# A change to a kernel

A Trainium2 kernel in Tile for eight cores. Each change is traced through the code before it is run; then its result is given, and at the end why.

## The inputs

From the reference program:

~~~python
D_MODEL = 1024
BATCH = 1
SEQ = 512
DEPTH = 1
CHUNK = 64
ATT_HEADS = 8
ATT_KV_HEADS = 2
HEAD_DIM = 64
WINDOW = 128
WIN_CHUNKS = WINDOW // CHUNK
ATT_WIDTH = ATT_HEADS * HEAD_DIM
KV_WIDTH = ATT_KV_HEADS * HEAD_DIM
SSD_INNER = D_MODEL
SSD_HEAD_DIM = 64
SSD_HEADS = SSD_INNER // SSD_HEAD_DIM
SSD_GROUPS = 2
SSD_STATE = 64
CONV_WIDTH = 4
SSD_CONV_DIM = SSD_INNER + 2 * SSD_GROUPS * SSD_STATE
DT_MIN = 0.001
DT_MAX = 0.1
N_EXPERT_GROUPS = 4
EXPERTS_PER_GROUP = 8
N_EXPERTS = N_EXPERT_GROUPS * EXPERTS_PER_GROUP
TOP_K_INNER = 2
D_FF_EXPERT = 256
PLE_DIM = 256
LN_EPS = 1e-5
RMS_EPS = 1e-5
DN_ALPHA = (2 * DEPTH) ** 0.25
DN_BETA = (8 * DEPTH) ** -0.25
NEG_INF = -1e30
IN_PROJ_DIM = ATT_WIDTH + 2 * KV_WIDTH + SSD_INNER + SSD_CONV_DIM + SSD_HEADS + 2 * D_MODEL
kernel_name = 'hybrid_swa_ssd_hmoe_deepnorm'
~~~

The reference program's inputs, by name, type and shape, before any split over the cores:

~~~text
x: bfloat16 [1, 512, 1024]
p: bfloat16 [1, 1, 512, 256]
ln0_w: bfloat16 [1024]
ln0_b: bfloat16 [1024]
w_in: bfloat16 [1, 1024, 5136]
b_gate: bfloat16 [1, 2, 1024]
conv_w: bfloat16 [1, 4, 1280]
conv_b: bfloat16 [1, 1280]
dt_bias: bfloat16 [1, 16]
a_log: bfloat16 [1, 16]
d_skip: bfloat16 [1, 16]
ssd_norm_w: bfloat16 [1, 1024]
sinks: bfloat16 [1, 8]
w_out_attn: bfloat16 [1, 512, 1024]
w_out_ssd: bfloat16 [1, 1024, 1024]
w_out: bfloat16 [1, 1024, 1024]
ln1_w: bfloat16 [1, 1024]
ln1_b: bfloat16 [1, 1024]
w_router_group: bfloat16 [1, 1024, 4]
b_router_group: bfloat16 [1, 4]
w_router_expert: bfloat16 [1, 1024, 32]
b_router_expert: bfloat16 [1, 32]
w_exp_gate: bfloat16 [1, 4, 8, 1024, 256]
w_exp_up: bfloat16 [1, 4, 8, 1024, 256]
w_exp_down: bfloat16 [1, 4, 8, 256, 1024]
w_ple: bfloat16 [1, 256, 1024]
w_ple_gate: bfloat16 [1, 1024, 1024]
b_ple_gate: bfloat16 [1, 1024]
ln2_w: bfloat16 [1, 1024]
ln2_b: bfloat16 [1, 1024]
~~~

## The kernel

This version passes the check below. Parts that the changes do not touch are left out, as marked.

~~~python
import numpy as np
import ml_dtypes
from concourse import mybir
import concourse.bass as bass
BF = mybir.dt.bfloat16
F32 = mybir.dt.float32
AF = mybir.ActivationFunctionType
OP = mybir.AluOpType
AX = mybir.AxisListType
C8 = ("core_a", "core_b", "hbm")
GROUPS = [list(range(8))]
ALPHA = 2.0 ** 0.25
NEG = -1e30
CAP = 64
def input_shard_spec():
    exp = (None, ("core_a", "core_b"), "hbm", None, None)
    return {
        "p": (None, None, C8, None),
        "b_gate": (None, None, C8),
        "dt_bias": (None, C8),
        "a_log": (None, C8),
        "d_skip": (None, C8),
        "sinks": (None, C8),
        "w_exp_gate": exp,
        "w_exp_up": exp,
        "w_exp_down": exp,
    }
def _consts():
    i = np.arange(128)
    ident = np.eye(128, dtype=np.float32)
    ustrict = (i[:, None] < i[None, :]).astype(np.float32)
    uincl = (i[:, None] <= i[None, :]).astype(np.float32)
    ones = np.ones((128, 384), np.float32)
    iota = np.broadcast_to(np.arange(CAP, dtype=np.float32), (128, CAP))
# ... lines 35 to 50 left out
def kernel(tc, ins, outs):
    E = mybir.EngineType
    with tc.manual_schedule(engines={E.Activation, E.PE, E.DVE, E.SP}):
        _body(tc, ins, outs)
def _body(tc, ins, outs):
# ... lines 56 to 62 left out
    wpool_cm = tc.tile_pool(name="w", bufs=1)
    p1_cm = tc.tile_pool(name="ps1", bufs=1, space=bass.MemoryType.PSUM)
    pp_cm = tc.tile_pool(name="ps", bufs=7, space=bass.MemoryType.PSUM)
    with wpool_cm as W, pp_cm as PP, p1_cm as P1:
        def ps(name, shape=(128, 512), dt=F32):
            return PP.tile(list(shape), dt, tag="ps", name=name)
        def ps1(name, shape=(128, 512), dt=F32):
            return P1.tile(list(shape), dt, tag="ps1", name=name)
# ... lines 71 to 74 left out
        def sb(name, shape, dt=BF):
            return W.tile(list(shape), dt, name=name, tag="t_" + share.get(name, name))
        xx = sb("xx", [128, 2, 4, 1024])
        x, xn = xx[:, 0], xx[:, 1]
        xv = ins["x"][0].rearrange("(b p) d -> p b d", p=128)
# ... lines 80 to 110 left out
        ident, uincl, ones_b = (cb[:, 128 * j:128 * (j + 1)] for j in range(3))
        ux = cb[:, 128:640]
        maskneg, ustr = cb[:, 640:768], cb[:, 768:896]
        iota = cb[:, 896:896 + CAP]
        sel = cb[:, 896 + CAP:896 + CAP + 256].rearrange("p (b t) -> p b t", b=4)
        identf, swapf = (cf[:, 128 * j:128 * (j + 1)] for j in range(2))
# ... lines 117 to 133 left out
        def big(out, in_, depth=3, after=None):
            i = nc.sync.dma_start(out=out, in_=in_)
            for j in ([flight[-depth]] if len(flight) >= depth else []) + ([after] if after is not None else []):
                tc.add_manual_dep(i.ins, j.ins.name, mybir.DependencyInfo(mybir.DependencyClass.Sync, mybir.DependencyReason.DATA), reason="bounded prefetch")
            flight.append(i)
# ... lines 139 to 151 left out
        xo = sb("xo", [128, 512])
# ... lines 153 to 161 left out
        wrb = sb("wrb", [128, 8, 36])
        gd(out=wrb[:, :, 0:4], in_=ins["w_router_group"][0].rearrange("(k p) c -> p k c", p=128))
        gd(out=wrb[:, :, 4:36], in_=ins["w_router_expert"][0].rearrange("(k p) c -> p k c", p=128))
        rb = sb("rb", [1, 36])
# ... lines 166 to 172 left out
        po = sb("po", [64, 256])
        gd(out=po[:], in_=ins["p"][0, 0])
        cn = sb("cn", [128, 8], F32)
# ... lines 176 to 179 left out
        xp = sb("xp", [128, 2, 516])
        nc.vector.memset(xp[:, :, 0:3], 0.0)
        def warm(name, n):
            pw_ = ps1("warm" + name)
            for _ in range(n):
                nc.tensor.matmul(pw_[:], one5[:, 0:128], one5[:], start=True, stop=True)
        def rstd_act(var_ap, out_ap, scale=1.0):
            nc.scalar.activation(out_ap, var_ap, AF.Ln, scale=scale, bias=cn[0:out_ap.shape[0], 0:1])
            nc.scalar.activation(out_ap, out_ap, AF.Exp, scale=-0.5)
# ... lines 189 to 193 left out
        vf = sb("vf", [128, 56], F32)
        def stats0(b):
            for c in range(2):
                nc.vector.bn_stats(st0[:, b, c, :], x[:, b, 512 * c:512 * c + 512])
            nc.vector.bn_aggr(mv0[:, b, :], st0[:, b].rearrange("p a c -> p (a c)"))
        warm("0", 8)
        pT = [ps("pT%d" % u, [128, 2, 512], BF) for u in range(4)]
        pva = ps1("pva", [128, 50], BF)
        def norm0(b):
            nc.vector.tensor_scalar(xn[:, b, :], x[:, b, :], mv0[:, b, 0:1], rs0[:, b:b + 1], OP.subtract, OP.mult)
        def trans0(b):
            for k in range(8):
                nc.tensor.transpose(pT[k // 2][:, k % 2, 128 * b:128 * b + 128], xn[:, b, 128 * k:128 * k + 128], ident)
# ... lines 207 to 215 left out
        stats0(3)
        nc.vector.tensor_copy(vf[:, 0:16], pva[:, 0:16])
        rstd_act(mv0[:, 3, 1:2], rs0[:, 3:4])
        nc.vector.tensor_scalar(mv0[:, 2, :], sa0[:], 1.0 / 1024, None, OP.mult)
# ... lines 220 to 227 left out
        trans0(2)
        for k in range(8):
            src = pT[k // 2][:, k % 2, :]
            if k in (0, 3, 6):
                nc.scalar.activation(hT[:, k, :], src, AF.Identity, scale=vf[:, k:k + 1], bias=vf[:, 8 + k:9 + k])
            else:
                nc.vector.tensor_scalar(hT[:, k, :], src, vf[:, k:k + 1], vf[:, 8 + k:9 + k], OP.mult, OP.add)
        nc.tensor.transpose(pva[:, 16:50], vr[:], ident[0:34, 0:34])
        nc.vector.tensor_copy(vf[:, 16:50], pva[:, 16:50])
        psr = ps1("psr", [128, 7])
        nc.tensor.matmul(psr[:], ones_b[0:1, :], srow[:, 0:7], start=True, stop=True)
        sv = sb("sv", [128, 8], F32)
        nc.vector.tensor_copy(sv[:, 0:2], psr[:, 0:2])
# ... lines 241 to 243 left out
        nc.vector.tensor_copy(sv[:, 6:7], psr[:, 6:7])
        def proj(name, w):
            pt = ps(name)
            for k in range(8):
                nc.tensor.matmul(pt[:], w[:, k, :], hT[:, k, :], start=(k == 0), stop=(k == 7))
            return pt
        pvd = ps("pvd", [128, 4, 66])
        for b in range(4):
            for k in range(8):
# ... lines 253 to 262 left out
        nc.scalar.activation(d2[:], d1[:], AF.Abs)
        nc.scalar.activation(d3[:], d2[:], AF.Exp, scale=-1.0)
        nc.scalar.activation(d2[:], d3[:], AF.Ln, bias=1.0)
        nc.scalar.preload_act_table_set("exp_and_others")
# ... lines 267 to 269 left out
        nc.vector.scalar_tensor_tensor(dtt[:], d1[:], 0.0, d2[:], OP.max, OP.add)
        nc.vector.scalar_tensor_tensor(dA[:], dtt[:], -1.0, sv[:, 2:4].unsqueeze(1).to_broadcast([128, 4, 2]), OP.mult, OP.mult)
        nc.vector.tensor_copy(dAb[:, 0], dA[:])
        nc.vector.tensor_tensor(dAb[:, 1], dA[:], dAb[:, 0], OP.subtract)
        qT = sb("qT", [64, 512])
        kT = sb("kT", [64, 512])
        nc.scalar.activation(qT[:], pqk[0:64, :], AF.Copy)
        nc.vector.tensor_copy(kT[:], pqk[64:128, :])
        px = proj("px", wx)
        nc.scalar.activation(xp[:, 0, 3:515], px[:], AF.Copy)
        pac = ps1("pac", [128, 4, 2])
        for i in range(2):
            nc.tensor.matmul(pac[:], uincl, dAb[:, i], start=(i == 0), stop=False, skip_group_check=True)
        for c in range(3):
            for i in range(2):
                nc.tensor.matmul(pac[:, c + 1:4, :], ones_b, dAb[:, i, c:c + 1, :].to_broadcast([128, 3 - c, 2]), start=False, stop=(c == 2 and i == 1), skip_group_check=True)
        nac = sb("nac", [128, 4, 2], F32)
        nc.vector.tensor_scalar(nac[:], pac[:], -1.0, None, OP.mult)
        prow = [ps("prow0"), ps("prow1")]
        rowm = sb("rowm", [128, 2, 4, 128], F32)
        LL = sb("LL", [128, 2, 1280])
        offs = [0, 512, 896, 1152]
        def prow_mm(h):
            for c in range(4):
                for i in range(2):
                    nc.tensor.matmul(prow[h][:, 128 * c:512], dAb[:, i, c, h:h + 1].to_broadcast([128, 128]), ux[:, 0:512 - 128 * c], start=(c == 0 and i == 0), stop=(c == 3 and i == 1), skip_group_check=True)
        def rowmask(h):
            nc.vector.tensor_tensor(rowm[:, h], prow[h][:].rearrange("p (b l) -> p b l", b=4), maskneg.unsqueeze(1).to_broadcast([128, 4, 128]), OP.add)
        def decay(h):
            for q in range(4):
                if q < 3:
                    nc.scalar.activation(LL[:, h, offs[q] + 128:offs[q] + 512 - 128 * q], prow[h][:, 128 * (q + 1):512], AF.Exp, bias=nac[:, q, h:h + 1])
                nc.scalar.activation(LL[:, h, offs[q]:offs[q] + 128], rowm[:, h, q, :], AF.Exp, bias=nac[:, q, h:h + 1])
        prow_mm(0)
        rowmask(0)
        decay(0)
        sc = sb("sc", [128, 4, 256], F32)
        nc.gpsimd.memset(sc[:, 0, 0:128], NEG)
        psc = [ps("psc0", [128, 2, 256]), ps("psc1", [128, 2, 256])]
        for i in range(4):
            k0 = max(0, 128 * (i - 1))
            c0 = 128 if i == 0 else 0
            nc.tensor.matmul(psc[i // 2][:, i % 2, c0:256], qT[:, 128 * i:128 * i + 128], kT[:, k0:128 * (i + 1)], start=True, stop=True)
        prow_mm(1)
        pbc = proj("pbc", wbc)
        nc.vector.scalar_tensor_tensor(sc[:, 0, 128:256], psc[0][:, 0, 128:256], 0.125, ab[:, 128:256], OP.mult, OP.add)
        nc.vector.scalar_tensor_tensor(sc[:, 1, :], psc[0][:, 1, :], 0.125, ab[:, 0:256], OP.mult, OP.add)
        nc.vector.scalar_tensor_tensor(sc[:, 2:4, :], psc[1][:], 0.125, ab[:, 0:256].unsqueeze(1).to_broadcast([128, 2, 256]), OP.mult, OP.add)
        rowmask(1)
        dg = sb("dg", [128, 2, 4, 128])
        for c in range(2):
            for j in range(4):
                nc.vector.tensor_scalar(dg[:, c, j, :], ident, vf[:, 16 + 4 * c + j:17 + 4 * c + j], None, OP.mult)
        mx = sb("mx", [128, 4], F32)
        nmx = sb("nmx", [128, 4], F32)
        es = sb("es", [128, 4], F32)
        sm = sb("sm", [128, 4], F32)
        nc.vector.tensor_reduce(mx[:], sc[:], AX.X, OP.max)
        nc.vector.tensor_scalar(nmx[:], mx[:], sv[:, 6:7], -1.0, OP.max, OP.mult)
        nc.vector.tensor_copy(xp[:, 1, 3:515], pbc[:])
        hbg = sb("hbg", [128, 2], F32)
        nc.vector.tensor_scalar(hbg[:], vf[:, 24:26], 0.5, None, OP.mult)
        nc.vector.tensor_scalar(dts[:], dtt[:], 0.0625, None, OP.mult)
        ddg = sb("ddg", [128, 128])
        nc.vector.tensor_scalar(ddg[:], ident, sv[:, 4:5], None, OP.mult)
        nc.scalar.activation(es[:], nmx[:], AF.Exp, bias=sv[:, 6:7])
        pe = sb("pe", [128, 4, 256])
        for i in range(4):
            nc.scalar.activation(pe[:, i, :], sc[:, i, :], AF.Exp, bias=nmx[:, i:i + 1], accum_out=sm[:, i:i + 1])
        pair_n = []
        def pair_stats(src, mv):
            st = sb("stp%d" % len(pair_n), [128, 12], F32)
            pair_n.append(1)
            nc.vector.bn_stats(st[:, 0:6], src)
            psw = ps1("psw%d" % len(pair_n), [128, 6])
            nc.tensor.matmul(psw[:], swapf, st[:, 0:6], start=True, stop=True)
            nc.vector.tensor_copy(st[:, 6:12], psw[:])
            nc.vector.bn_aggr(mv, st[:])
        def conv(name, c):
            pt = ps(name)
            for j in range(4):
                nc.tensor.matmul(pt[:], dg[:, c, j, :], xp[:, c, j:j + 512], start=(j == 0), stop=False)
            nc.tensor.matmul(pt[:], cbr[:, 128 * c:128 * c + 128], one5[0:1, :], start=False, stop=True)
            return pt
        pcx = conv("pcx", 0)
        pcb = conv("pcb", 1)
        pz = proj("pz", wz)
        xsT = sb("xsT", [128, 512])
        thx = sb("thx", [128, 512])
        Bt = sb("Bt", [64, 512])
        Ct = sb("Ct", [64, 512])
        thb = sb("thb", [128, 512])
        nc.scalar.activation(thx[:], pcx[:], AF.Tanh, scale=0.5)
        nc.vector.scalar_tensor_tensor(xsT[:], thx[:], 1.0, pcx[:], OP.add, OP.mult)
        nc.scalar.activation(thb[:], pcb[:], AF.Tanh, scale=0.5)
        nc.vector.scalar_tensor_tensor(Bt[:], thb[0:64, :], 1.0, pcb[0:64, :], OP.add, OP.mult)
        nc.vector.scalar_tensor_tensor(Ct[:], thb[64:128, :], 1.0, pcb[64:128, :], OP.add, OP.mult)
        decay(1)
        nc.vector.tensor_tensor(sm[:], sm[:], es[:], OP.add)
        nc.vector.reciprocal(es[:], sm[:])
        for i in range(4):
            nc.vector.tensor_scalar(pe[:, i, :], pe[:, i, :], es[:, i:i + 1], None, OP.mult)
        pxs = ps("pxs", [128, 4, 128], BF)
        for b in range(4):
            nc.tensor.transpose(pxs[:, b, :], xsT[:, 128 * b:128 * b + 128], ident)
        pg = [ps("pg0"), ps("pg1"), ps("pg2", [128, 256])]
        gap = [pg[0][:], pg[1][:, 0:384], pg[2][:], pg[1][:, 384:512]]
        for q in range(4):
            nc.tensor.matmul(gap[q], Bt[:, 128 * q:128 * q + 128], Ct[:, 128 * q:512], start=True, stop=True)
        pT2 = ps("pT2", [128, 8, 128], BF)
        for i in range(4):
            if i > 0:
                nc.tensor.transpose(pT2[:, 2 * i, :], pe[:, i, 0:128], ident)
            nc.tensor.transpose(pT2[:, 2 * i + 1, :], pe[:, i, 128:256], ident)
        xdt = sb("xdt", [128, 4, 2, 64])
        nc.vector.tensor_tensor(xdt[:], pxs[:].rearrange("p b (h e) -> p b h e", h=2), dts[:].unsqueeze(3).to_broadcast([128, 4, 2, 64]), OP.mult)
        MM = sb("MM", [128, 2, 1280])
        Gb = sb("Gb", [128, 1280])
# ... lines 388 to 403 left out
        pgt = [None, None]
        def gate_act(j):
            nc.scalar.activation(s1g[:, :, 64 * j:64 * j + 64], pgt[j][:].rearrange("p (s t) -> p s t", s=8), AF.Tanh, scale=0.5, bias=hbg[:, j:j + 1])
        pgt[0] = proj("pgt0", wg[:, 0])
        py = ps("py")
        nc.tensor.matmul(py[:], ddg[:], xsT[:], start=True, stop=False, skip_group_check=True)
        for q in range(4):
            n = 512 - 128 * q
            for h in range(2):
                nc.tensor.matmul(py[64 * h:64 * h + 64, 128 * q:512], xdt[:, q, h, :], MM[:, h, offs[q]:offs[q] + n], start=False, stop=(q == 3), skip_group_check=True)
        pat = ps("pat")
        for i in range(4):
            if i > 0:
                nc.tensor.matmul(pat[:, 128 * i:128 * i + 128], v[:, i - 1].rearrange("p u d -> p (u d)"), pTs[:, 2 * i, :], start=True, stop=False)
            nc.tensor.matmul(pat[:, 128 * i:128 * i + 128], v[:, i].rearrange("p u d -> p (u d)"), pTs[:, 2 * i + 1, :], start=(i == 0), stop=True)
        nc.vector.tensor_tensor(s1y[:], py[:].rearrange("p (s t) -> p s t", s=8), sz[:].rearrange("p (s t) -> p s t", s=8), OP.mult)
        nc.scalar.activation(s1t[:], pat[:].rearrange("p (s t) -> p s t", s=8), AF.Copy)
        pgt[1] = proj("pgt1", wg[:, 1])
        for j in range(2):
            gate_act(j)
        nc.scalar.preload_act_table_set("natural_log_exp_and_others")
        mvo = sb("mvo", [128, 2], F32)
        rso = sb("rso", [128, 1], F32)
        ho = sb("ho", [128, 512], F32)
        pair_stats(xo[:], mvo[:])
        nc.gpsimd.tensor_scalar(rso[:], mvo[:, 1:2], 1e-5, None, OP.add)
        nc.gpsimd.tensor_tensor(rso[:], rso[:], cn[:, 1:2], OP.pow)
        nc.vector.scalar_tensor_tensor(ho[:], xo[:], mvo[:, 0:1], rows["ln0_w"][:], OP.subtract, OP.mult)
        nc.vector.scalar_tensor_tensor(ho[:], ho[:], rso[:], rows["ln0_b"][:], OP.mult, OP.add)
        nc.gpsimd.tensor_scalar(ho[:], ho[:], ALPHA, None, OP.mult)
        wr = sb("wr", [128, 8, 36], F32)
        wrl = sb("wrl", [128, 8, 36], F32)
        nc.vector.tensor_copy(wr[:], wrb[:])
        nc.vector.tensor_tensor(wrl[:], wr[:], vf[:, 34:42].unsqueeze(2).to_broadcast([128, 8, 36]), OP.mult)
        onef = sb("onef", [128, 64], F32)
        nc.gpsimd.memset(onef[:], 1.0)
        rbf = sb("rbf", [1, 36], F32)
        nc.vector.tensor_copy(rbf[:], rb[:])
        with tc.collective(replica_groups=GROUPS, shared_outs=[r1g[:], r1t[:], r1y[:]], sems=3) as cc:
            e1 = []
            for n, (d_, s_) in enumerate(((r1y, s1y), (r1t, s1t), (r1g, s1g))):
                e1.append(cc.remote_dma_broadcast_einops(d_[:], s_[:], remote_sem=cc.sems[n], rearrange="R p S f -> S p R f"))
            for n, d_ in ((0, r1y), (1, r1t), (2, r1g)):
                cc.wait_inc(cc.sems[n], e1[n], acquire=[d_[:]])
        wpl = sb("wpl", [128, 2, 1024])
        big(wpl[:], ins["w_ple"][0].rearrange("(k p) c -> p k c", p=128), 2)
        weg = sb("weg", [128, 4, 8, 256])
        weu = sb("weu", [128, 4, 8, 256])
        for e in range(4):
            big(weg[:, e], ins["w_exp_gate"][0, 0, e].rearrange("(k p) f -> p k f", p=128), 2)
            big(weu[:, e], ins["w_exp_up"][0, 0, e].rearrange("(k p) f -> p k f", p=128), 2)
        wed = sb("wed", [128, 4, 2, 1024])
        for e in range(4):
            big(wed[:, e], ins["w_exp_down"][0, 0, e].rearrange("(k p) d -> p k d", p=128), 2)
        wpg = sb("wpg", [128, 8, 1024])
        wpv = ins["w_ple_gate"][0].rearrange("(k p) c -> p k c", p=128)
        for j in range(4):
            big(wpg[:, 2 * j:2 * j + 2], wpv[:, 2 * j:2 * j + 2], 2)
        pws = ps1("pws", [64, 2, 36])
        for k in range(8):
            nc.tensor.matmul(pws[:, 0, :], onef[:], wrl[:, k, :], start=(k == 0), stop=(k == 7))
        for k in range(8):
            nc.tensor.matmul(pws[:, 1, :], vf[:, 42 + k:43 + k].to_broadcast([128, 64]), wr[:, k, :], start=(k == 0), stop=False)
        nc.tensor.matmul(pws[:, 1, :], onef[0:1, :], rbf[:], start=False, stop=True)
        wsum = sb("wsum", [64, 2, 36], F32)
        nc.vector.tensor_copy(wsum[:], pws[:])
        pob = sb("pob", [128, 2, 64])
        ppo = ps1("ppo", [128, 2, 64], BF)
        for k in range(2):
            nc.tensor.transpose(ppo[:, k, :], po[:, 128 * k:128 * k + 128], ident[0:64, 0:64])
        nc.vector.tensor_copy(pob[:], ppo[:])
        sq = sb("sq", [128, 8, 64])
        nc.scalar.activation(sq[:], r1y[:], AF.Square)
        yw = sb("yw", [128, 8, 64])
        nc.vector.tensor_tensor(yw[:], r1y[:], vf[:, 26:34].unsqueeze(2).to_broadcast([128, 8, 64]), OP.mult)
        prs = ps("prs", [128, 2, 64])
        for g in range(2):
            for r in range(4):
                nc.tensor.matmul(prs[:, g, :], ones_b, sq[:, 4 * g + r, :], start=(r == 0), stop=(r == 3))
        rsn = sb("rsn", [128, 2, 64], F32)
        rstd_act(prs[:], rsn[:], scale=1.0 / 512)
        att = sb("att", [128, 4, 64])
        rpair = r1t[:].rearrange("p (r u) f -> p r u f", u=2)
        nc.vector.tensor_tensor(att[:], rpair[:, :, 0], rpair[:, :, 1], OP.add)
        yn = sb("yn", [128, 2, 4, 64])
        nc.vector.tensor_tensor(yn[:], yw[:].rearrange("p (g r) t -> p g r t", g=2), rsn[:].unsqueeze(2).to_broadcast([128, 2, 4, 64]), OP.mult)
        pya = ps("pya", [128, 8, 64])
        for j in range(8):
# ... lines 492 to 530 left out
        r2 = sb("r2", [128, 4, 1024])
# ... lines 532 to 535 left out
        with tc.collective(replica_groups=GROUPS, shared_outs=[r2[:], r2m[:], r2w[:]], sems=4) as cc:
            AGP = dict(repeat="R (a b) f -> S (R a) b f", sizes={"b": 4})
            def send_h(c):
                return cc.remote_dma_broadcast_einops(r2[:, :, 512 * c:512 * c + 512], s2[64 * c:64 * c + 64, :], remote_sem=cc.sems[c], **AGP)
            lg = sb("lg", [64, 36], F32)
# ... lines 541 to 568 left out
            cc.wait_inc(cc.sems[2], im, acquire=[r2m[:]])
            cc.wait_inc(cc.sems[0], i0, acquire=[r2[:, :, 0:512]])
            cc.wait_inc(cc.sems[1], i1, acquire=[r2[:, :, 512:1024]])
            cc.wait_inc(cc.sems[3], iw, acquire=[r2w[:]])
        nc.gpsimd.tensor_scalar(h1[:], h1c[:], rs1[:], None, OP.mult)
        nc.gpsimd.tensor_tensor(h1[:], h1[:], rows["ln1_b"][:], OP.add)
        warm("2", 5)
        h1b = sb("h1b", [128, 4, 128])
        phb = ps("phb", [128, 4, 128], BF)
        for k in range(4):
            nc.tensor.transpose(phb[:, k, :], s2[:, 128 * k:128 * k + 128], ident)
        nc.scalar.activation(h1b[:], phb[:], AF.Copy)
        pu = sb("pu", [128, 512])
        ppl = ps1("ppl")
        for k in range(2):
            for c in range(2):
                nc.tensor.matmul(ppl[64 * c:64 * c + 64, :], pob[:, k, :], wpl[:, k, 512 * c:512 * c + 512], start=(k == 0), stop=(k == 1), skip_group_check=True)
        nc.vector.tensor_scalar(pu[:], ppl[:], 0.5, None, OP.mult)
        mk = sb("mk", [128, 4, 4])
        nc.vector.tensor_copy(mk[:], r2m[:, :, bass.ds(pid * 4, 4)])
        ppos = ps("ppos", [128, 4, 4])
        nc.tensor.matmul(ppos[:], ustr, mk[:], start=True, stop=False, skip_group_check=True)
        for c in range(3):
            nc.tensor.matmul(ppos[:, c + 1:4, :], ones_b, mk[:, c:c + 1, :].to_broadcast([128, 3 - c, 4]), start=False, stop=(c == 2), skip_group_check=True)
        far = sb("far", [128, 4, 4], F32)
        nc.vector.tensor_scalar(far[:], mk[:], -1.0, -8192.0, OP.add, OP.mult)
        pos = sb("pos", [128, 4, 4], F32)
        nc.vector.tensor_tensor(pos[:], ppos[:], far[:], OP.add)
        cmh = sb("cmh", [128, 4, 4])
        Pm = sb("Pm", [128, 4, 4, CAP])
        xg = sb("xg", [128, 8, 4 * CAP])
        act = sb("act", [128, 4, 2, CAP])
        PT = sb("PT", [128, 2, 4, 128])
        wsl = sb("wsl", [128, 2], F32)
        ysl = sb("ysl", [128, 2, 1024])
        s3 = sb("s3", [128, 2, 4, 512])
        sgm = sb("sgm", [128, 2, CAP], F32)
        def slots(first):
            pPT = ps("pPT", [128, 8, 128], BF)
            for i in range(2):
                for b in range(4):
                    nc.tensor.transpose(pPT[:, 4 * i + b, :], Pm[:, b, 2 * i:2 * i + 2, :].rearrange("p e c -> p (e c)"), ident)
            nc.vector.tensor_copy(PT[:].rearrange("p i b t -> p (i b) t"), pPT[:])
            if first:
                nc.vector.tensor_copy(cmh[:], r2w[:, :, bass.ds(pid * 4, 4)])
            pw = ps("pw", [128, 2, 4])
            for i in range(2):
                for b in range(4):
                    nc.tensor.matmul(pw[:, i, :], Pm[:, b, 2 * i:2 * i + 2, :].rearrange("p e c -> p (e c)"), cmh[:, b, :], start=(b == 0), stop=(b == 3))
            for i in range(2):
                for j in range(2):
                    nc.vector.tensor_scalar(wsl[64 * j:64 * j + 64, i:i + 1], pw[64 * j:64 * j + 64, i, 2 * i + j:2 * i + j + 1], 0.5, None, OP.mult)
        def moe_pass(first):
            for b in range(4):
                nc.vector.tensor_tensor(Pm[:, b], iota.unsqueeze(1).to_broadcast([128, 4, CAP]), pos[:, b, :].unsqueeze(2).to_broadcast([128, 4, CAP]), OP.is_equal)
            for k in range(0, 8, 2):
                pt = ps("pgx%d" % k, [128, 2, 4 * CAP])
                for kk in range(2):
                    for b in range(4):
                        nc.tensor.matmul(pt[:, kk, :], r2[:, b, 128 * (k + kk):128 * (k + kk) + 128], Pm[:, b].rearrange("p e c -> p (e c)"), start=(b == 0), stop=(b == 3))
                if k % 4 == 0:
                    nc.scalar.activation(xg[:, k:k + 2, :], pt[:], AF.Copy)
                else:
                    nc.vector.tensor_copy(xg[:, k:k + 2, :], pt[:])
            for e in range(4):
                pgu = ps("pgu%d" % e, [128, 4, CAP])
                for t, w in ((0, weg), (1, weu)):
                    for f in range(2):
                        for k in range(8):
                            nc.tensor.matmul(pgu[:, 2 * t + f, :], w[:, e, k, 128 * f:128 * f + 128], xg[:, k, CAP * e:CAP * e + CAP], start=(k == 0), stop=(k == 7))
                nc.scalar.activation(sgm[:], pgu[:, 0:2, :], AF.Tanh, scale=0.5)
                nc.vector.scalar_tensor_tensor(sgm[:], sgm[:], 1.0, pgu[:, 0:2, :], OP.add, OP.mult)
                nc.vector.tensor_tensor(act[:, e], sgm[:], pgu[:, 2:4, :], OP.mult)
                if e == 1:
                    slots(first)
            for c in range(2):
                for i in range(2):
                    pd = ps("pd%d%d" % (i, c))
                    for j in range(2):
                        e = 2 * i + j
                        for f in range(2):
                            nc.tensor.matmul(pd[64 * j:64 * j + 64, :], act[:, e, f, :], wed[:, e, f, 512 * c:512 * c + 512], start=(f == 0), stop=(f == 1), skip_group_check=True)
                    if i == 0:
                        nc.scalar.activation(ysl[:, i, 512 * c:512 * c + 512], pd[:], AF.Copy, scale=wsl[:, i:i + 1])
                    else:
                        nc.vector.tensor_scalar(ysl[:, i, 512 * c:512 * c + 512], pd[:], wsl[:, i:i + 1], None, OP.mult)
            for c in range(2):
                for b in range(4):
                    po_ = ps("po%d%d" % (b, c))
                    for i in range(2):
                        nc.tensor.matmul(po_[:], PT[:, i, b, :], ysl[:, i, 512 * c:512 * c + 512], start=(i == 0), stop=(i == 1))
                    dst = s3[:, c, b, :]
                    if not first:
                        nc.vector.tensor_tensor(dst, dst, po_[:], OP.add)
                    elif b % 2 == 0:
                        nc.scalar.activation(dst, po_[:], AF.Copy)
                    else:
                        nc.vector.tensor_copy(dst, po_[:])
        pct = ps("pct", [128, 4])
        for b in range(4):
            nc.tensor.matmul(pct[:], ones_b, mk[:, b, :], start=(b == 0), stop=(b == 3))
        cmax = sb("cmax", [128, 1], F32)
        cint = sb("cint", [128, 1], mybir.dt.int32)
        nc.vector.tensor_reduce(cmax[:], pct[:], AX.X, OP.max)
        nc.vector.tensor_copy(cint[:], cmax[:])
        moe_pass(True)
        cnt = nc.values_load(cint[0:1, 0:1], min_val=0, max_val=512)
        with tc.If(cnt > CAP):
            with tc.For_i(0, (cnt + (CAP - 1)) // CAP - 1, 1):
                nc.vector.tensor_scalar(pos[:], pos[:], -float(CAP), None, OP.add)
                moe_pass(False)
        h2 = sb("h2", [128, 512], F32)
        sg = sb("sg", [128, 512], F32)
        pgl = ps1("pgl")
        for k in range(8):
            for c in range(2):
                nc.tensor.matmul(pgl[64 * c:64 * c + 64, :], h1b[:, k % 4, 64 * (k // 4):64 * (k // 4) + 64], wpg[:, k, 512 * c:512 * c + 512], start=(k == 0), stop=False, skip_group_check=True)
        for c in range(2):
            nc.tensor.matmul(pgl[64 * c:64 * c + 64, :], ones_b[0:1, 0:64], brow[:, 512 * c:512 * c + 512], start=False, stop=True, skip_group_check=True)
        nc.scalar.activation(sg[:], pgl[:], AF.Tanh, scale=0.5)
        nc.scalar.preload_act_table_set("natural_log_exp_and_others")
        nc.vector.scalar_tensor_tensor(sg[:], sg[:], 1.0, pu[:], OP.add, OP.mult)
        nc.vector.scalar_tensor_tensor(h2[:], h1[:], ALPHA, sg[:], OP.mult, OP.add)
        r3 = sb("r3", [128, 2, 4, 512])
        with tc.collective(replica_groups=GROUPS, shared_outs=[r3[:]], sems=2) as cc:
            incs = [cc.remote_dma_broadcast_einops(r3[:, c], s3[:, c], remote_sem=cc.sems[c], rearrange="R (S a) b f -> S (R a) b f", sizes={"a": 16}) for c in range(2)]
            for c in range(2):
# ... lines 696 to 717 left out
~~~

## The check

Each version is built for the chip and then run in the instruction-level simulator with its race detector on. The run must end, and the outputs must be finite and agree with the reference within bounds. A version can fail by a data race, a semaphore race, a deadlock, NaN or inf, wrong values, a read of memory that it has not written, or a refusal by the build. The simulator fills memory that was never written with NaN and refuses most reads of bytes that still belong to an earlier tile. Tile gives a tile its slot at its first write; tiles of one tag take their slots in the order in which the code first writes them, while other ready work may be reordered; a deadlock over slots is found when the kernel is built.

## Change 1, to the kernel above

~~~diff
--- before.py
+++ after.py
@@ -12,6 +12,7 @@
 ALPHA = 2.0 ** 0.25
 NEG = -1e30
 CAP = 64
+CAP2 = 32
 def input_shard_spec():
     exp = (None, ("core_a", "core_b"), "hbm", None, None)
     return {
@@ -228,12 +229,14 @@
         trans0(2)
         for k in range(8):
             src = pT[k // 2][:, k % 2, :]
-            if k in (0, 3, 6):
+            if k in (0, 1, 6):
                 nc.scalar.activation(hT[:, k, :], src, AF.Identity, scale=vf[:, k:k + 1], bias=vf[:, 8 + k:9 + k])
             else:
                 nc.vector.tensor_scalar(hT[:, k, :], src, vf[:, k:k + 1], vf[:, 8 + k:9 + k], OP.mult, OP.add)
         nc.tensor.transpose(pva[:, 16:50], vr[:], ident[0:34, 0:34])
         nc.vector.tensor_copy(vf[:, 16:50], pva[:, 16:50])
+        vfb = sb("vfb", [128, 16])
+        nc.vector.tensor_copy(vfb[:], pva[:, 34:50])
         psr = ps1("psr", [128, 7])
         nc.tensor.matmul(psr[:], ones_b[0:1, :], srow[:, 0:7], start=True, stop=True)
         sv = sb("sv", [128, 8], F32)
@@ -275,6 +278,10 @@
         kT = sb("kT", [64, 512])
         nc.scalar.activation(qT[:], pqk[0:64, :], AF.Copy)
         nc.vector.tensor_copy(kT[:], pqk[64:128, :])
+        dg = sb("dg", [128, 2, 4, 128])
+        for c in range(2):
+            for j in range(4):
+                nc.vector.tensor_scalar(dg[:, c, j, :], ident, vf[:, 16 + 4 * c + j:17 + 4 * c + j], None, OP.mult)
         px = proj("px", wx)
         nc.scalar.activation(xp[:, 0, 3:515], px[:], AF.Copy)
         pac = ps1("pac", [128, 4, 2])
@@ -300,6 +307,20 @@
                 if q < 3:
                     nc.scalar.activation(LL[:, h, offs[q] + 128:offs[q] + 512 - 128 * q], prow[h][:, 128 * (q + 1):512], AF.Exp, bias=nac[:, q, h:h + 1])
                 nc.scalar.activation(LL[:, h, offs[q]:offs[q] + 128], rowm[:, h, q, :], AF.Exp, bias=nac[:, q, h:h + 1])
+        pair_n = []
+        def pair_stats(src, mv, between=None):
+            st = sb("stp%d" % len(pair_n), [128, 12], F32)
+            pair_n.append(1)
+            nc.vector.bn_stats(st[:, 0:6], src)
+            if between is not None:
+                between()
+            psw = ps1("psw%d" % len(pair_n), [128, 6])
+            nc.tensor.matmul(psw[:], swapf, st[:, 0:6], start=True, stop=True)
+            nc.vector.tensor_copy(st[:, 6:12], psw[:])
+            nc.vector.bn_aggr(mv, st[:])
+        mvo = sb("mvo", [128, 2], F32)
+        rso = sb("rso", [128, 1], F32)
+        ho = sb("ho", [128, 512], F32)
         prow_mm(0)
         rowmask(0)
         decay(0)
@@ -316,35 +337,26 @@
         nc.vector.scalar_tensor_tensor(sc[:, 1, :], psc[0][:, 1, :], 0.125, ab[:, 0:256], OP.mult, OP.add)
         nc.vector.scalar_tensor_tensor(sc[:, 2:4, :], psc[1][:], 0.125, ab[:, 0:256].unsqueeze(1).to_broadcast([128, 2, 256]), OP.mult, OP.add)
         rowmask(1)
-        dg = sb("dg", [128, 2, 4, 128])
-        for c in range(2):
-            for j in range(4):
-                nc.vector.tensor_scalar(dg[:, c, j, :], ident, vf[:, 16 + 4 * c + j:17 + 4 * c + j], None, OP.mult)
+        nc.vector.tensor_copy(xp[:, 1, 3:515], pbc[:])
+        pair_stats(xo[:], mvo[:])
+        nc.gpsimd.tensor_scalar(rso[:], mvo[:, 1:2], 1e-5, None, OP.add)
+        nc.gpsimd.tensor_tensor(rso[:], rso[:], cn[:, 1:2], OP.pow)
         mx = sb("mx", [128, 4], F32)
         nmx = sb("nmx", [128, 4], F32)
         es = sb("es", [128, 4], F32)
         sm = sb("sm", [128, 4], F32)
         nc.vector.tensor_reduce(mx[:], sc[:], AX.X, OP.max)
         nc.vector.tensor_scalar(nmx[:], mx[:], sv[:, 6:7], -1.0, OP.max, OP.mult)
-        nc.vector.tensor_copy(xp[:, 1, 3:515], pbc[:])
         hbg = sb("hbg", [128, 2], F32)
         nc.vector.tensor_scalar(hbg[:], vf[:, 24:26], 0.5, None, OP.mult)
         nc.vector.tensor_scalar(dts[:], dtt[:], 0.0625, None, OP.mult)
         ddg = sb("ddg", [128, 128])
         nc.vector.tensor_scalar(ddg[:], ident, sv[:, 4:5], None, OP.mult)
+        decay(1)
         nc.scalar.activation(es[:], nmx[:], AF.Exp, bias=sv[:, 6:7])
         pe = sb("pe", [128, 4, 256])
         for i in range(4):
             nc.scalar.activation(pe[:, i, :], sc[:, i, :], AF.Exp, bias=nmx[:, i:i + 1], accum_out=sm[:, i:i + 1])
-        pair_n = []
-        def pair_stats(src, mv):
-            st = sb("stp%d" % len(pair_n), [128, 12], F32)
-            pair_n.append(1)
-            nc.vector.bn_stats(st[:, 0:6], src)
-            psw = ps1("psw%d" % len(pair_n), [128, 6])
-            nc.tensor.matmul(psw[:], swapf, st[:, 0:6], start=True, stop=True)
-            nc.vector.tensor_copy(st[:, 6:12], psw[:])
-            nc.vector.bn_aggr(mv, st[:])
         def conv(name, c):
             pt = ps(name)
             for j in range(4):
@@ -352,6 +364,12 @@
             nc.tensor.matmul(pt[:], cbr[:, 128 * c:128 * c + 128], one5[0:1, :], start=False, stop=True)
             return pt
         pcx = conv("pcx", 0)
+        pws = ps1("pws", [64, 2, 36])
+        for j in range(2):
+            for k in range(8):
+                nc.tensor.matmul(pws[:, j, :], vfb[:, 8 * j + k:8 * j + k + 1].to_broadcast([128, 64]), wrb[:, k, :], start=(k == 0), stop=(j == 0 and k == 7))
+        nc.tensor.matmul(pws[:, 1, :], ones_b[0:1, 0:64], rb[:], start=False, stop=True)
+        wsum = sb("wsum", [64, 2, 36], F32)
         pcb = conv("pcb", 1)
         pz = proj("pz", wz)
         xsT = sb("xsT", [128, 512])
@@ -364,7 +382,6 @@
         nc.scalar.activation(thb[:], pcb[:], AF.Tanh, scale=0.5)
         nc.vector.scalar_tensor_tensor(Bt[:], thb[0:64, :], 1.0, pcb[0:64, :], OP.add, OP.mult)
         nc.vector.scalar_tensor_tensor(Ct[:], thb[64:128, :], 1.0, pcb[64:128, :], OP.add, OP.mult)
-        decay(1)
         nc.vector.tensor_tensor(sm[:], sm[:], es[:], OP.add)
         nc.vector.reciprocal(es[:], sm[:])
         for i in range(4):
@@ -422,23 +439,17 @@
         for j in range(2):
             gate_act(j)
         nc.scalar.preload_act_table_set("natural_log_exp_and_others")
-        mvo = sb("mvo", [128, 2], F32)
-        rso = sb("rso", [128, 1], F32)
-        ho = sb("ho", [128, 512], F32)
-        pair_stats(xo[:], mvo[:])
-        nc.gpsimd.tensor_scalar(rso[:], mvo[:, 1:2], 1e-5, None, OP.add)
-        nc.gpsimd.tensor_tensor(rso[:], rso[:], cn[:, 1:2], OP.pow)
+        pob = sb("pob", [128, 2, 64])
+        ppo = ps1("ppo", [128, 2, 64], BF)
+        for k in range(2):
+            nc.tensor.transpose(ppo[:, k, :], po[:, 128 * k:128 * k + 128], ident[0:64, 0:64])
+        nc.vector.tensor_copy(pob[:], ppo[:])
         nc.vector.scalar_tensor_tensor(ho[:], xo[:], mvo[:, 0:1], rows["ln0_w"][:], OP.subtract, OP.mult)
         nc.vector.scalar_tensor_tensor(ho[:], ho[:], rso[:], rows["ln0_b"][:], OP.mult, OP.add)
         nc.gpsimd.tensor_scalar(ho[:], ho[:], ALPHA, None, OP.mult)
-        wr = sb("wr", [128, 8, 36], F32)
         wrl = sb("wrl", [128, 8, 36], F32)
-        nc.vector.tensor_copy(wr[:], wrb[:])
-        nc.vector.tensor_tensor(wrl[:], wr[:], vf[:, 34:42].unsqueeze(2).to_broadcast([128, 8, 36]), OP.mult)
-        onef = sb("onef", [128, 64], F32)
-        nc.gpsimd.memset(onef[:], 1.0)
-        rbf = sb("rbf", [1, 36], F32)
-        nc.vector.tensor_copy(rbf[:], rb[:])
+        nc.vector.tensor_tensor(wrl[:], wrb[:], vf[:, 34:42].unsqueeze(2).to_broadcast([128, 8, 36]), OP.mult)
+        nc.vector.tensor_copy(wsum[:], pws[:])
         with tc.collective(replica_groups=GROUPS, shared_outs=[r1g[:], r1t[:], r1y[:]], sems=3) as cc:
             e1 = []
             for n, (d_, s_) in enumerate(((r1y, s1y), (r1t, s1t), (r1g, s1g))):
@@ -459,19 +470,12 @@
         wpv = ins["w_ple_gate"][0].rearrange("(k p) c -> p k c", p=128)
         for j in range(4):
             big(wpg[:, 2 * j:2 * j + 2], wpv[:, 2 * j:2 * j + 2], 2)
-        pws = ps1("pws", [64, 2, 36])
-        for k in range(8):
-            nc.tensor.matmul(pws[:, 0, :], onef[:], wrl[:, k, :], start=(k == 0), stop=(k == 7))
-        for k in range(8):
-            nc.tensor.matmul(pws[:, 1, :], vf[:, 42 + k:43 + k].to_broadcast([128, 64]), wr[:, k, :], start=(k == 0), stop=False)
-        nc.tensor.matmul(pws[:, 1, :], onef[0:1, :], rbf[:], start=False, stop=True)
-        wsum = sb("wsum", [64, 2, 36], F32)
-        nc.vector.tensor_copy(wsum[:], pws[:])
-        pob = sb("pob", [128, 2, 64])
-        ppo = ps1("ppo", [128, 2, 64], BF)
+        pu = sb("pu", [128, 512])
+        ppl = ps1("ppl")
         for k in range(2):
-            nc.tensor.transpose(ppo[:, k, :], po[:, 128 * k:128 * k + 128], ident[0:64, 0:64])
-        nc.vector.tensor_copy(pob[:], ppo[:])
+            for c in range(2):
+                nc.tensor.matmul(ppl[64 * c:64 * c + 64, :], pob[:, k, :], wpl[:, k, 512 * c:512 * c + 512], start=(k == 0), stop=(k == 1), skip_group_check=True)
+        nc.vector.tensor_scalar(pu[:], ppl[:], 0.5, None, OP.mult)
         sq = sb("sq", [128, 8, 64])
         nc.scalar.activation(sq[:], r1y[:], AF.Square)
         yw = sb("yw", [128, 8, 64])
@@ -572,18 +576,13 @@
             cc.wait_inc(cc.sems[3], iw, acquire=[r2w[:]])
         nc.gpsimd.tensor_scalar(h1[:], h1c[:], rs1[:], None, OP.mult)
         nc.gpsimd.tensor_tensor(h1[:], h1[:], rows["ln1_b"][:], OP.add)
-        warm("2", 5)
+        warm("2", 7)
         h1b = sb("h1b", [128, 4, 128])
         phb = ps("phb", [128, 4, 128], BF)
         for k in range(4):
             nc.tensor.transpose(phb[:, k, :], s2[:, 128 * k:128 * k + 128], ident)
         nc.scalar.activation(h1b[:], phb[:], AF.Copy)
-        pu = sb("pu", [128, 512])
-        ppl = ps1("ppl")
-        for k in range(2):
-            for c in range(2):
-                nc.tensor.matmul(ppl[64 * c:64 * c + 64, :], pob[:, k, :], wpl[:, k, 512 * c:512 * c + 512], start=(k == 0), stop=(k == 1), skip_group_check=True)
-        nc.vector.tensor_scalar(pu[:], ppl[:], 0.5, None, OP.mult)
+        warm("3", 4)
         mk = sb("mk", [128, 4, 4])
         nc.vector.tensor_copy(mk[:], r2m[:, :, bass.ds(pid * 4, 4)])
         ppos = ps("ppos", [128, 4, 4])
@@ -603,51 +602,57 @@
         ysl = sb("ysl", [128, 2, 1024])
         s3 = sb("s3", [128, 2, 4, 512])
         sgm = sb("sgm", [128, 2, CAP], F32)
-        def slots(first):
-            pPT = ps("pPT", [128, 8, 128], BF)
-            for i in range(2):
+        def moe_pass(first, cap):
+            n, per = 4 * cap // 128, 128 // cap
+            flat = lambda t, k: t[:].rearrange(k)
+            Pv = flat(Pm, "p b e c -> p (b e c)")[:, 0:16 * cap].rearrange("p (b e c) -> p b e c", b=4, e=4)
+            Pf = flat(Pm, "p b e c -> p (b e c)")[:, 0:16 * cap].rearrange("p (b s) -> p b s", b=4)
+            xv = flat(xg, "p k s -> p (k s)")[:, 0:32 * cap].rearrange("p (k s) -> p k s", k=8)
+            av = flat(act, "p e f c -> p (e f c)")[:, 0:8 * cap].rearrange("p (e f c) -> p e f c", e=4, f=2)
+            for b in range(4):
+                nc.vector.tensor_tensor(Pv[:, b], iota[:, 0:cap].unsqueeze(1).to_broadcast([128, 4, cap]), pos[:, b, :].unsqueeze(2).to_broadcast([128, 4, cap]), OP.is_equal)
+            for k in range(0, 8, 2):
+                pt = ps("pgx%d" % k, [128, 2, 4 * cap])
+                for kk in range(2):
+                    for b in range(4):
+                        nc.tensor.matmul(pt[:, kk, :], r2[:, b, 128 * (k + kk):128 * (k + kk) + 128], Pf[:, b], start=(b == 0), stop=(b == 3))
+                if k % 4 == 0:
+                    nc.scalar.activation(xv[:, k:k + 2, :], pt[:], AF.Copy)
+                else:
+                    nc.vector.tensor_copy(xv[:, k:k + 2, :], pt[:])
+            pPT = ps("pPT", [128, 4 * n, 128], BF)
+            for i in range(n):
                 for b in range(4):
-                    nc.tensor.transpose(pPT[:, 4 * i + b, :], Pm[:, b, 2 * i:2 * i + 2, :].rearrange("p e c -> p (e c)"), ident)
-            nc.vector.tensor_copy(PT[:].rearrange("p i b t -> p (i b) t"), pPT[:])
+                    nc.tensor.transpose(pPT[:, 4 * i + b, :], Pf[:, b, 128 * i:128 * i + 128], ident)
             if first:
                 nc.vector.tensor_copy(cmh[:], r2w[:, :, bass.ds(pid * 4, 4)])
-            pw = ps("pw", [128, 2, 4])
-            for i in range(2):
-                for b in range(4):
-                    nc.tensor.matmul(pw[:, i, :], Pm[:, b, 2 * i:2 * i + 2, :].rearrange("p e c -> p (e c)"), cmh[:, b, :], start=(b == 0), stop=(b == 3))
-            for i in range(2):
-                for j in range(2):
-                    nc.vector.tensor_scalar(wsl[64 * j:64 * j + 64, i:i + 1], pw[64 * j:64 * j + 64, i, 2 * i + j:2 * i + j + 1], 0.5, None, OP.mult)
-        def moe_pass(first):
-            for b in range(4):
-                nc.vector.tensor_tensor(Pm[:, b], iota.unsqueeze(1).to_broadcast([128, 4, CAP]), pos[:, b, :].unsqueeze(2).to_broadcast([128, 4, CAP]), OP.is_equal)
-            for k in range(0, 8, 2):
-                pt = ps("pgx%d" % k, [128, 2, 4 * CAP])
-                for kk in range(2):
-                    for b in range(4):
-                        nc.tensor.matmul(pt[:, kk, :], r2[:, b, 128 * (k + kk):128 * (k + kk) + 128], Pm[:, b].rearrange("p e c -> p (e c)"), start=(b == 0), stop=(b == 3))
-                if k % 4 == 0:
-                    nc.scalar.activation(xg[:, k:k + 2, :], pt[:], AF.Copy)
-                else:
-                    nc.vector.tensor_copy(xg[:, k:k + 2, :], pt[:])
+            nc.vector.tensor_copy(PT[:, 0:n].rearrange("p i b t -> p (i b) t"), pPT[:])
             for e in range(4):
-                pgu = ps("pgu%d" % e, [128, 4, CAP])
+                pgu = ps("pgu%d" % e, [128, 4, cap])
                 for t, w in ((0, weg), (1, weu)):
                     for f in range(2):
                         for k in range(8):
-                            nc.tensor.matmul(pgu[:, 2 * t + f, :], w[:, e, k, 128 * f:128 * f + 128], xg[:, k, CAP * e:CAP * e + CAP], start=(k == 0), stop=(k == 7))
-                nc.scalar.activation(sgm[:], pgu[:, 0:2, :], AF.Tanh, scale=0.5)
-                nc.vector.scalar_tensor_tensor(sgm[:], sgm[:], 1.0, pgu[:, 0:2, :], OP.add, OP.mult)
-                nc.vector.tensor_tensor(act[:, e], sgm[:], pgu[:, 2:4, :], OP.mult)
+                            nc.tensor.matmul(pgu[:, 2 * t + f, :], w[:, e, k, 128 * f:128 * f + 128], xv[:, k, cap * e:cap * e + cap], start=(k == 0), stop=(k == 7))
+                nc.scalar.activation(sgm[:, :, 0:cap], pgu[:, 0:2, :], AF.Tanh, scale=0.5)
+                nc.vector.scalar_tensor_tensor(sgm[:, :, 0:cap], sgm[:, :, 0:cap], 1.0, pgu[:, 0:2, :], OP.add, OP.mult)
+                nc.vector.tensor_tensor(av[:, e], sgm[:, :, 0:cap], pgu[:, 2:4, :], OP.mult)
+                if e == 0:
+                    pw = ps("pw", [128, n, 4])
+                    for i in range(n):
+                        for b in range(4):
+                            nc.tensor.matmul(pw[:, i, :], Pf[:, b, 128 * i:128 * i + 128], cmh[:, b, :], start=(b == 0), stop=(b == 3))
                 if e == 1:
-                    slots(first)
-            for c in range(2):
-                for i in range(2):
+                    for i in range(n):
+                        for j in range(per):
+                            js = slice(cap * j, cap * j + cap)
+                            nc.vector.tensor_scalar(wsl[js, i:i + 1], pw[js, i, per * i + j:per * i + j + 1], 0.5, None, OP.mult)
+            for c in range(2):
+                for i in range(n):
                     pd = ps("pd%d%d" % (i, c))
-                    for j in range(2):
-                        e = 2 * i + j
+                    for j in range(per):
+                        e = per * i + j
                         for f in range(2):
-                            nc.tensor.matmul(pd[64 * j:64 * j + 64, :], act[:, e, f, :], wed[:, e, f, 512 * c:512 * c + 512], start=(f == 0), stop=(f == 1), skip_group_check=True)
+                            nc.tensor.matmul(pd[cap * j:cap * j + cap, :], av[:, e, f, :], wed[:, e, f, 512 * c:512 * c + 512], start=(f == 0), stop=(f == 1), skip_group_check=True)
                     if i == 0:
                         nc.scalar.activation(ysl[:, i, 512 * c:512 * c + 512], pd[:], AF.Copy, scale=wsl[:, i:i + 1])
                     else:
@@ -655,8 +660,8 @@
             for c in range(2):
                 for b in range(4):
                     po_ = ps("po%d%d" % (b, c))
-                    for i in range(2):
-                        nc.tensor.matmul(po_[:], PT[:, i, b, :], ysl[:, i, 512 * c:512 * c + 512], start=(i == 0), stop=(i == 1))
+                    for i in range(n):
+                        nc.tensor.matmul(po_[:], PT[:, i, b, :], ysl[:, i, 512 * c:512 * c + 512], start=(i == 0), stop=(i == n - 1))
                     dst = s3[:, c, b, :]
                     if not first:
                         nc.vector.tensor_tensor(dst, dst, po_[:], OP.add)
@@ -671,12 +676,13 @@
         cint = sb("cint", [128, 1], mybir.dt.int32)
         nc.vector.tensor_reduce(cmax[:], pct[:], AX.X, OP.max)
         nc.vector.tensor_copy(cint[:], cmax[:])
-        moe_pass(True)
+        moe_pass(True, CAP)
         cnt = nc.values_load(cint[0:1, 0:1], min_val=0, max_val=512)
         with tc.If(cnt > CAP):
-            with tc.For_i(0, (cnt + (CAP - 1)) // CAP - 1, 1):
-                nc.vector.tensor_scalar(pos[:], pos[:], -float(CAP), None, OP.add)
-                moe_pass(False)
+            nc.vector.tensor_scalar(pos[:], pos[:], -float(CAP - CAP2), None, OP.add)
+            with tc.For_i(0, (cnt - CAP + (CAP2 - 1)) // CAP2, 1):
+                nc.vector.tensor_scalar(pos[:], pos[:], -float(CAP2), None, OP.add)
+                moe_pass(False, CAP2)
         h2 = sb("h2", [128, 512], F32)
         sg = sb("sg", [128, 512], F32)
         pgl = ps1("pgl")
~~~

### Trace

**Step 1, the diff in order.**
- Constant `CAP2 = 32`.
- `hT` evacuation: k=1 moves to ScalarE, k=3 moves to VectorE.
- New `vfb` [128,16] bf16, copied from `pva[:, 34:50]`.
- `dg` is built earlier, right after `kT`.
- `pair_stats`, `mvo`, `rso` and `ho` are declared earlier, and the `xo` statistics (`psw1`, tag ps1) now run after `rowmask(1)`. The `xp[:, 1]` copy moves ahead of `mx`.
- `decay(1)` moves before the `es` and `pe` activations.
- `pws` (tag ps1) and its matmuls move between `pcx` and `pcb`, with operands `vfb`, `wrb`, `rb`. `wsum` is declared there.
- Before the first collective: `pob`/`ppo` (tag ps1) are inserted. `wr`, `onef`, `rbf` go. The `wsum` copy from `pws` comes after `wrl`.
- `pu`/`ppl` (tag ps1) move up behind the weight loads. `warm("2", 7)` and `warm("3", 4)` also use ps1.
- `moe_pass(first, cap)` absorbs `slots`, with views sized by `cap`. The overflow loop uses 32 slots per expert.

**Step 2, `hT` evacuation.** `pT[0]` holds k=0,1, both now read by ScalarE. `pT[1]` holds k=2,3, both read by VectorE. `pT[3]` holds k=6 (ScalarE) and k=7 (VectorE) in one bank, and Tile serializes same-bank pairs of two engines within a tensor. All eight k values are still written once.

**Step 3, `vfb`.** Do the columns match? Old code used `vf[:, 34:42]` and `vf[:, 42 + k]`, and `vf[:, 16:50]` is a copy of `pva[:, 16:50]`. Column 8j+k of `vfb` is `pva` column 34+8j+k, so j=0,k=0 gives 34 and j=1,k=7 gives 49. `pva` is already bf16, so nothing is rounded. The read begins 68 bytes in, element aligned. `pva` is released before `psr` is first written, and the `vfb` copy precedes that point in VectorE order.

**Step 4, `dg`, `xo` statistics, `decay(1)`.** `dg` reads `vf[:, 16:24]`, written earlier. `psw1` needs the ps1 slot from `pac`, whose last reader is the `nac` copy, earlier on VectorE. `psw1` is then read by `tensor_copy(st[:, 6:12], psw[:])`, directly after its matmul, so its slot frees. `rso` reads `mvo` after `bn_aggr`. `decay(1)` reads `prow[1]`, `rowm[:, 1]` and `nac`, all produced before; its move shortens the life of `prow1`.

**Step 5, `pws` matmuls.** Both operands are bf16. j=0: start at k=0, stop at k=7. j=1: start at k=0, no stop, then the bias matmul of `ones_b[0:1, 0:64]` and `rb` has stop. The second start clears the bank's bits, not its data, as the Trainium skill's PSUM page says, and group j=0 is complete, so its sums stay. The shape 2 × 36 × 4 = 288 bytes fits one bank. Values equal the old sums, since bf16 products are summed in fp32.

**Step 6, the ps1 tag.** `p1_cm = tc.tile_pool(name="ps1", bufs=1, ...)` gives one slot. The order of first writes is now warm0, pva, psr, pac, psw1, pws, ppo, ppl and later ones. Who frees `pws`? The only visible reader is `nc.vector.tensor_copy(wsum[:], pws[:])`. Where does it stand? The new text is:

`ppo = ps1("ppo", [128, 2, 64], BF)`
`nc.tensor.transpose(ppo[:, k, :], ...)`
`nc.vector.tensor_copy(pob[:], ppo[:])`
two `ho` instructions on VectorE, then `wrl`
`nc.vector.tensor_copy(wsum[:], pws[:])`

The first transpose is the first write of `ppo`, so it needs the single slot. That slot belongs to `pws` until every accessor of `pws` is done, the `wsum` copy included. The `wsum` copy is behind the `pob` copy on VectorE, and the `pob` copy reads `ppo`.

**Step 7, can VectorE take the `wsum` copy first?** `with tc.manual_schedule(engines={E.Activation, E.PE, E.DVE, E.SP})` names both DVE and PE, which indicates that their order is the written one. VectorE's queue is strict FIFO, so at run time it cannot pass the `pob` copy either. The cycle is: ppo transpose → release of `pws` → `wsum` copy → `pob` copy in front of it → ppo transpose. In the old text each ps1 tile was read before the next was first written: `pws`, `wsum` copy, then `ppo`, `pob` copy. The unseen middle lines come before this block and cannot move the visible `wsum` copy ahead of `pob`. The cycle does not depend on data or timing.

**Step 8, `pu`/`ppl`.** `ppl` wants the slot after `ppo`, whose reader `pob` precedes it. `wpl` has its load a few lines up. No added cycle here.

**Step 9, first expert pass, cap=64.** n=2, per=2. `Pf` is [128,4,256], `xv` [128,8,256], `av` covers 512 columns: all the full tiles. `pPT` is 8 × 128 × 2 = 2048 bytes, one bank. `cmh` is written before the `pw` matmuls of e=0. `pw` is read at e=1 and lives across one more `pgu` in a pool of seven; the tiles then open are `pPT` (already copied), `pgu0`, `pw`, `pgu1`.

**Step 10, overflow passes, cap=32.** n=1, per=4. `Pf` uses 512 columns as [4,128]. `wsl` slices begin at partitions 0, 32, 64, 96, and `pd` outputs at the same starts, legal column tiles. `pw[js, 0, j]` picks expert j. `pos` is reduced by 32, then by 32 on trip one: total 64, so slots 64 to 95 match. Trips: cnt=65 gives (1+31)//32 = 1; cnt=97 gives 2; cnt=512 gives 14, reaching slot 511. Unchosen tokens stay near 8192, which 480 cannot bring down to the iota range. `po_` has start and stop both at i=0. The arithmetic holds.

**Step 11, weighing.** The numeric rewrites, the new operands and the cap=32 indices hold. One fault stands: `ppo` is first written while `pws` keeps the only ps1 slot, and the copy that frees it is queued behind the reader of `ppo`. Given written order on DVE, this is certain on every schedule and would be met at build, before any value exists. The remaining doubt is whether the builder might lift the `wsum` copy. The forecast is a deadlock over slots.

Verdict before the run: it deadlocks (chance of passing: 4 in 100).

### Result

The version deadlocked.

~~~text
concourse.bass_interp.DeadlockException: Deadlock detected!
Tile ppo_645 (needed by I-646, InstMatmult from kernel.py::445) is waiting for a slot of tag 'ps1' of pool 'ps1' (bufs=1); all of that tag's slots are held by pws_509.
If the tiles on a line above must be live at the same time, raise bufs= for their tag or give some of them another tag.
Core 0, ins I-647, InstMatmult from kernel.py::445 deadlocked waiting for instruction I-646, InstMatmult from kernel.py::445 to start in instruction I-647
Core 0, ins I-648, InstTensorCopy from kernel.py::446 deadlocked waiting for instruction I-647, InstMatmult from kernel.py::445 to complete in instruction I-648
Core 0, ins I-648, InstTensorCopy from kernel.py::446 deadlocked waiting for instruction I-646, InstMatmult from kernel.py::445 to complete in instruction I-648
Core 0, ins I-649, InstTensorScalarPtr from kernel.py::447 deadlocked waiting for instruction I-648, InstTensorCopy from kernel.py::446 to start in instruction I-649
Core 0, ins I-650, InstTensorScalarPtr from kernel.py::448 deadlocked waiting for instruction I-649, InstTensorScalarPtr from kernel.py::447 to complete in instruction I-650
Core 0, ins I-651, InstTensorScalarPtr from kernel.py::449 deadlocked waiting for instruction I-650, InstTensorScalarPtr from kernel.py::448 to complete in instruction I-651
Core 0, ins I-653, InstTensorTensor from kernel.py::451 deadlocked waiting for instruction I-650, InstTensorScalarPtr from kernel.py::448 to start in instruction I-653
Core 0, ins I-654, InstTensorCopy from kernel.py::452 deadlocked waiting for instruction I-653, InstTensorTensor from kernel.py::451 to start in instruction I-654
Core 0, ins I-688, InstMatmult from kernel.py::477 deadlocked waiting for instruction I-648, InstTensorCopy from kernel.py::446 to complete in instruction I-688
Core 0, ins I-688, InstMatmult from kernel.py::477 deadlocked waiti
~~~

## Trying a fix

Step 6 found it. Tile ppo_645, needed by transpose I-646, lacks the only ps1 slot, held by pws_509; the wsum copy, I-654, sits behind pob copy I-648. The repair can place the wsum copy before the first ppo transpose, keeping bufs=1.

~~~diff
--- before.py
+++ after.py
@@ -440,4 +440,5 @@
             gate_act(j)
         nc.scalar.preload_act_table_set("natural_log_exp_and_others")
+        nc.vector.tensor_copy(wsum[:], pws[:])
         pob = sb("pob", [128, 2, 64])
         ppo = ps1("ppo", [128, 2, 64], BF)
@@ -450,5 +451,4 @@
         wrl = sb("wrl", [128, 8, 36], F32)
         nc.vector.tensor_tensor(wrl[:], wrb[:], vf[:, 34:42].unsqueeze(2).to_broadcast([128, 8, 36]), OP.mult)
-        nc.vector.tensor_copy(wsum[:], pws[:])
         with tc.collective(replica_groups=GROUPS, shared_outs=[r1g[:], r1t[:], r1y[:]], sems=3) as cc:
             e1 = []
~~~

The wsum copy then waits only for the pws matmuls, which stand far ahead, so pws leaves ps1 before ppo is written; ppo and ppl are each read before the next tile. No tile or byte is added. The remaining risk lies in what the deadlock hid: pu, dg or ho may share an SBUF tag in left-out lines now that they move earlier, or the 32-slot pass may fail. The printed arithmetic favours a pass. Chance of passing: 80 in 100.

The patched version passed the check.

The run confirms that the ring over `ps1` is gone and no further fault shows in the check; the patched version was not run on a chip. The patch cures the fault and keeps every other line of the change. Moving the `ppo` block behind the old `wsum` copy would also break the ring. The forecast guessed at left-out lines. Its "dg or ho" is half wrong: the first write of `ho` does not move earlier.

## Why change 1 failed

The pool behind `ps1(...)` has `bufs=1`, so every accessor of one tile must finish before the next is first written. The rule comes from the message and from the statement that a slot is taken at first write. Before the change the `wsum` copy stood directly in front of the `ppo` block. No data value or timing enters.

On a chip. The build stops while the instructions are being ordered, so no program exists and nothing reaches a chip.

The trace in hindsight. Step 6 decided it, and step 7 closed the ring. The message does not itself say that `pws` is held for the `wsum` copy; that comes from the code, and the passing run of the patched version bears it out.

Step 7 overstates one thing: "In the old text each ps1 tile was read before the next was first written". The `warm` tiles, from `warm("0", 8)` and `warm("2", 5)`, are never read, though `pws` and `ppo` do follow that pattern. Its claim that DVE and PE keep written order was inferred from the `manual_schedule` line; the message supports it with its waits for an instruction to start.

The trip counts of step 10 recount correctly: 1, 2 and 14, last slot 511. The failing run did not exercise steps 2 to 5 and 8 to 10. The patched version keeps those lines and met no error in the simulator; whether its inputs entered the overflow loop is not shown.

To carry over. When a tile of a `bufs=1` tag is filled earlier, or another tile of that tag is inserted after it, check that no reader of the earlier tile waits, through its data or through the written order on its engine, for anything that needs the next tile. Placing the earlier tile's last reader before the next tile's first write is the plain way to ensure this.
